# A change to a kernel

A Trainium2 kernel in raw Bass. Each change is traced through the code before it is run; then its result is given, and at the end why.

## The inputs

From the reference program:

~~~python
D_MODEL = 1024
BATCH = 1
SEQ = 128
DEPTH = 2
DEC_BATCH = 1
DEC_SEQ = 512
PAST_LEN = 128
GRID_W = 64
N_MIXERS = 2
N_A_LAYERS = (DEPTH + 1) // 2
N_B_LAYERS = DEPTH // 2
EXPAND = 2
D_INNER = EXPAND * D_MODEL
HYENA_ORDER = 2
FILTER_EMB = 33
FILTER_BANDS = (FILTER_EMB - 1) // 2
FILTER_HIDDEN = 64
DECAY_TARGET = 1e-2
FAST_DECAY_PCT = 0.3
SLOW_DECAY_PCT = 1.5
MIN_DECAY = math.log(DECAY_TARGET) / SLOW_DECAY_PCT
MAX_DECAY = math.log(DECAY_TARGET) / FAST_DECAY_PCT
HEAD_SIZE = 64
N_HEADS = D_INNER // HEAD_SIZE
DECAY_LORA = 64
ICLR_LORA = 64
N_SHIFT_MIX = 6
NORM_EPS = 1e-6
GN_EPS = 64e-5
kernel_name = "hyena_rwkv7_prefix_diffusion_step"
~~~

The reference program's inputs, by name, type and shape:

~~~text
x_prompt: float32 [1, 128, 1024]
x_sample: float32 [1, 512, 1024]
state_rwkv_fwd: float32 [1, 1, 32, 64, 64]
state_rwkv_bwd: float32 [1, 1, 32, 64, 64]
c: float32 [1, 1024]
c_ctx: float32 [1024]
ada_w: float32 [2, 1024, 3072]
ada_b: float32 [2, 3072]
norm_pre: float32 [2, 1024]
norm_post: float32 [2, 1024]
hy_w_in: float32 [1, 1024, 8192]
hy_b_in: float32 [1, 8192]
hy_conv_w: float32 [1, 3, 6144]
hy_conv_b: float32 [1, 6144]
hy_f_w1: float32 [1, 33, 64]
hy_f_b1: float32 [1, 64]
hy_f_w2: float32 [1, 64, 64]
hy_f_b2: float32 [1, 64]
hy_f_w3: float32 [1, 64, 64]
hy_f_b3: float32 [1, 64]
hy_f_freq: float32 [1, 64]
hy_f_w4: float32 [1, 64, 8192]
hy_fft_bias: float32 [1, 2, 2048]
hy_w_out: float32 [1, 2048, 1024]
hy_b_out: float32 [1, 1024]
rw_mu: float32 [1, 6, 1024]
rw_w_r: float32 [1, 1024, 2048]
rw_w_k: float32 [1, 1024, 2048]
rw_w_v: float32 [1, 1024, 2048]
rw_w_z: float32 [1, 1024, 2048]
rw_w0: float32 [1, 2, 2048]
rw_w1: float32 [1, 2, 1024, 64]
rw_w2: float32 [1, 2, 64, 2048]
rw_a0: float32 [1, 2, 2048]
rw_a1: float32 [1, 2, 1024, 64]
rw_a2: float32 [1, 2, 64, 2048]
rw_k_k: float32 [1, 2048]
rw_k_a: float32 [1, 2048]
rw_r_k: float32 [1, 2, 32, 64]
rw_gn_w: float32 [1, 2048]
rw_gn_b: float32 [1, 2048]
rw_w_o: float32 [1, 2048, 1024]
~~~

## The kernel

This version passes the check below. Parts that the changes do not touch are left out, as marked.

~~~python
import concourse.bass as bass
from concourse import mybir
from contextlib import ExitStack
import numpy as np
F32 = mybir.dt.float32
ALU = mybir.AluOpType
ACT = mybir.ActivationFunctionType
MUL, ADD, SUB = ALU.mult, ALU.add, ALU.subtract
P = 128
D = 1024
E = 2048
LS, LP = 512, 128
T = LS + LP
NT = T // P
# ... lines 15 to 20 left out
C = 64
NC = T // C
CS = LS // C
# ... lines 24 to 29 left out
TAB = {}
# ... lines 31 to 44 left out
        self.sem = stack.enter_context(nc.semaphore(name))
        self.name, self.marks, self.n, self.by = name, marks, 0, by
    def note(self, label):
        if not self.marks.get("counted"):
            self.marks[self.name, label] = self.n
    def per(self):
        return self.marks.get((self.name, "round"), 0)
    def did(self, ins, label=None):
        ins.then_inc(self.sem, self.by)
        self.n += self.by
        if not self.marks.get("counted"):
            self.marks[self.name, "round"] = max(self.n, self.per())
            if label is not None:
                self.marks[self.name, label] = self.n
        return ins
    def mark(self, label):
        return self.marks.get((self.name, label), 0)
    def now(self, label, i=None):
        return self.mark(label) if i is None else i * self.per() + (self.per() + self.mark(label))
    def before(self, label, i):
        return i * self.per() + self.mark(label)
# ... lines 66 to 71 left out
    def mm(out, lhsT, rhs, first=True, last=True):
        return nc.tensor.matmul(out, lhsT, rhs, start=first, stop=last)
    def stt(out, in0, scalar, in1, op0, op1):
        return nc.vector.scalar_tensor_tensor(out=out, in0=in0, scalar=scalar, in1=in1, op0=op0, op1=op1)
    def ts(out, in0, s1, s2, op0, op1=None):
        if op1 is None:
            return nc.vector.tensor_scalar(out, in0, s1, None, op0)
        return nc.vector.tensor_scalar(out, in0, s1, s2, op0, op1)
    def tt(out, a, b, op):
        return nc.vector.tensor_tensor(out, a, b, op)
    def act(out, in_, f, **kw):
        return nc.scalar.activation(out, in_, f, **kw)
    return mm, stt, ts, tt, act
def modulation(nc, A, G, M):
    mm, stt, ts, tt, act = make_ops(nc)
    ps, tab, col = G["ps"], G["tab"], G["col"]
    with ExitStack() as st:
        sb = lambda n, s: st.enter_context(nc.sbuf_tensor(n, s, F32))
# ... lines 90 to 92 left out
        RING = 3
# ... lines 94 to 183 left out
                def link(ins, label=None):
                    dv_.did(ins, label)
                    v.wait_ge(dv_.sem, dv_.here())
# ... lines 187 to 205 left out
    mm, stt, ts, tt, act = make_ops(nc)
    ps, tab = G["ps"], G["tab"]
    with ExitStack() as st:
        sb = lambda n, s: st.enter_context(nc.sbuf_tensor(f"{n}{l}", s, F32))
# ... lines 210 to 234 left out
                def link(ins, label=None):
                    dv_.did(ins, label)
                    v.wait_ge(dv_.sem, dv_.here())
# ... lines 238 to 254 left out
    mm, stt, ts, tt, act = make_ops(nc)
    ps, tab, fcol, hid = G["ps"], G["tab"], G["fcol"], G["hid"]
# ... lines 257 to 260 left out
        sb = lambda n, s: st.enter_context(nc.sbuf_tensor(n, s, F32))
# ... lines 262 to 284 left out
                def link(ins, label=None):
                    dv_.did(ins, label)
                    v.wait_ge(dv_.sem, dv_.here())
                for k in range(3):
                    v.wait_ge(pe_.sem, pe_.now(("mm", k)))
# ... lines 290 to 302 left out
def hyena_in(nc, A, G, M, hT):
    mm, stt, ts, tt, act = make_ops(nc)
    ps, tab, col = G["ps"], G["tab"], G["col"]
    w_v = A["hy_w_in"][0].rearrange("(k p) n -> p k n", p=P)
    pair = [ps[:, 2 * q:2 * q + 2, :].rearrange("p b n -> p (b n)") for q in range(4)]
    with ExitStack() as st:
        sb = lambda n, s: st.enter_context(nc.sbuf_tensor(n, s, F32))
# ... lines 310 to 319 left out
        s_z = st.enter_context(nc.semaphore("hy_pad_cleared"))
        pe_, ac_, dv_ = (Steps(nc, st, f"hyin_{n}", M) for n in ("pe", "act", "dve"))
        with nc.Block() as block:
# ... lines 323 to 345 left out
            def _(pe):
                ident = tab[:, TAB["ident"][0]:TAB["ident"][1]]
                pe_.start(pe)
                def transpose(s, i):
                    pe.wait_ge(dv_.sem, dv_.now(("conv", s), i))
                    pe.wait_ge(ac_.sem, ac_.before(("vt", s), i))
                    for j in range(NT):
                        src = cv[s][:, j // 2 + 2 * P * (j % 2):min(j // 2 + 2 * P * (j % 2) + 2 * P, LS):2] if j < 4 else cv[s][:, LS + 1:T + 1]
                        last = nc.tensor.transpose(pair[2 + s][:, j * P:(j + 1) * P], src, ident)
                    pe_.did(last, ("tr", s))
# ... lines 356 to 400 left out
                    def link(ins, label=None):
                        dv_.did(ins, label)
                        v.wait_ge(dv_.sem, dv_.here(i))
# ... lines 404 to 419 left out
def hyena_conv(nc, A, G, M):
    mm, stt, ts, tt, act = make_ops(nc)
    ps, hid = G["ps"], G["hid"]
    pair = [ps[:, 2 * q:2 * q + 2, :] for q in range(4)]
    w4_v = A["hy_f_w4"][0].rearrange("k (g n) -> k g n", g=4)
    JOBS = [("filt", 0, j) for j in range(NT)] + [("fix", 0)] + [("H", 0, q) for q in range(5)] + [("X", 0, q) for q in range(5)] \
        + [("filt", 1, j) for j in range(NT)] + [("fix", 1)] + [("inv", 0, q) for q in range(3)] \
        + [("H", 1, q) for q in range(5)] + [("X", 1, q) for q in range(5)] + [("inv", 1, q) for q in range(4)]
    slot = {job: n % 4 for n, job in enumerate(JOBS)}
    with ExitStack() as st:
        sb = lambda n, s: st.enter_context(nc.sbuf_tensor(n, s, F32))
# ... lines 431 to 438 left out
        H = sb("H", [P, 2, NT, CB])
        X = sb("X", [P, 2, NT, CB])
        Y = sb("Y", [P, 2, NT, CB])
# ... lines 442 to 449 left out
        s_l = {n: st.enter_context(nc.semaphore(f"conv_loaded_{n}")) for n in loads}
# ... lines 451 to 454 left out
        with nc.Block() as block:
# ... lines 456 to 482 left out
            def _(pe):
                pe_.start(pe)
                pe.wait_ge(s_dft, 16)
                with pe.Fori(0, NB) as i:
                    for n, job in enumerate(JOBS):
# ... lines 488 to 502 left out
                        elif kind in ("H", "X"):
                            m = job[2]
                            if kind == "H":
                                src = [hsd[:, 0, :, :], hsd[:, 1, :, :]]
                                pe.wait_ge(dv_.sem, dv_.now(("row0", o), i))
                            elif o == 0:
                                src = [vx[0][:, :, :]] * 2
                                if m == 0:
                                    pe.wait_ge(s_l["v"], i * 16 + 16)
                            else:
                                src = [vx[0][:, :, :]] * 2
# ... lines 514 to 557 left out
            def _(v):
                dv_.start(v)
                with v.Fori(0, NB) as i:
                    cnt = [0]
                    def link(ins, label=None):
                        dv_.did(ins, label)
                        v.wait_ge(dv_.sem, dv_.here(i))
# ... lines 565 to 588 left out
                    def spectrum(kind, o, dst):
                        if kind == "X" and o == 0:
                            v.wait_ge(pe_.sem, pe_.before(("inv", 1, 3), i))
                        for m in range(5):
                            job = (kind, o, m)
# ... lines 594 to 632 left out
                    for m in range(3):
                        job = ("inv", 0, m)
# ... lines 635 to 647 left out
                    for c4 in range(4):
                        job = ("inv", 1, c4)
                        v.wait_ge(pe_.sem, pe_.now(job, i))
                        q = pair[slot[job]]
                        dst = yout[:, c4, 0:LS].rearrange("p (t r) -> p r t", r=2)
# ... lines 653 to 655 left out
def out_proj(nc, A, G, M, l, w_dram):
    mm, stt, ts, tt, act = make_ops(nc)
    ps = G["ps"]
    HALF = D // 2
    RING = 6
    with ExitStack() as st:
        sb = lambda n, s: st.enter_context(nc.sbuf_tensor(f"{n}{l}", s, F32))
# ... lines 663 to 675 left out
        with nc.Block() as block:
            @block.sync
            def _(sp):
# ... lines 679 to 697 left out
                for j in range(NT):
                    sp.wait_ge(dv_.sem, dv_.now(("x", j)))
                    dst = A["x1_d"][j * P:(j + 1) * P, :] if l == 0 else (A["y_sample"][0, j * P:(j + 1) * P, :] if j < 4 else A["y_prompt"][0])
# ... lines 701 to 716 left out
                def link(ins, label=None):
                    dv_.did(ins, label)
                    v.wait_ge(dv_.sem, dv_.here())
# ... lines 720 to 745 left out
def rwkv_in(nc, A, G, M, hT):
    mm, stt, ts, tt, act = make_ops(nc)
    ps, col = G["ps"], G["col"]
# ... lines 749 to 752 left out
    U = 4
    with ExitStack() as st:
        sb = lambda n, s: st.enter_context(nc.sbuf_tensor(n, s, F32))
# ... lines 756 to 772 left out
        with nc.Block() as block:
# ... lines 774 to 789 left out
                def link(ins, label=None):
                    mx.did(ins, label)
                    v.wait_ge(mx.sem, mx.here())
# ... lines 793 to 821 left out
            def _(pe):
                pe.wait_ge(s_lw, 64)
                for n, b in enumerate(SEQ):
# ... lines 825 to 839 left out
                    with pe.Fori(0, ROUNDS) as i:
                        for u in range(U):
# ... lines 842 to 844 left out
                            else:
                                pe.wait_ge(ac_[b].sem, ac_[b].before(("out", u), i))
# ... lines 847 to 851 left out
            def _(a):
# ... lines 853 to 855 left out
                for bi, b in enumerate(BIG):
                    ac_[b].start(a)
                    with a.Fori(0, ROUNDS) as i:
                        for u in range(U):
                            a.wait_ge(pe_[b].sem, pe_[b].now(("proj", u), i))
                            if b == "z":
                                if u:
                                    a.wait_ge(dv_.sem, dv_.now(("z", u - 1), i))
                                else:
                                    a.wait_ge(dv_.sem, dv_.before(("z", U - 1), i))
# ... lines 866 to 870 left out
            def _(po):
                for u in range(U):
                    po.sem_inc(s_f[u], 1)
                for bi, b in enumerate(BIG):
                    with po.Fori(0, ROUNDS) as i:
                        for u in range(U):
# ... lines 877 to 880 left out
                            po.dma_start(A["rkvz_d"][bi, bass.ds(i * U * P + u * P, P), :], out[u][:, :]).then_inc(s_o[u], 16)
# ... lines 882 to 886 left out
def rwkv_scan(nc, A, G, M):
    mm, stt, ts, tt, act = make_ops(nc)
    ps, tab, col = G["ps"], G["tab"], G["col"]
    T_ = lambda n: tab[:, TAB[n][0]:TAB[n][1]]
    ident, heads, chunk = T_("ident"), T_("heads"), T_("chunk")
    between = T_("between").rearrange("p (l n) -> p l n", l=LEVELS)
    chosen = T_("chosen").rearrange("p (l n) -> p l n", l=LEVELS)
# ... lines 894 to 908 stand in the diff
    JOBS += [("TX", g, "act") for g in range(5)] + [("TA", g, "act") for g in range(5)]
    BANK = {(n, g): q % RING for q, (n, g, _) in enumerate(JOBS)}
    OWNER = {(n, g): e for n, g, e in JOBS}
    LORAS = [(1, 0), (1, 1), (0, 0), (0, 1)]
    LORA_AT = [(3, 1), (4, 0), (4, 1), (5, 0)]
# ... lines 914 to 921 stand in the diff
        r, k, v, z = (sb(f"e_{n}", [P, T]) for n in "rkvz")
        pcl, gpc = sb("e_pc", [P, 8]), sb("e_gpc", [P, 2])
        omka = sb("e_omka", [P, 1])
# ... lines 925 to 931 stand in the diff
        BDar = sb("BDar", [P, NU, 2, P])
        BDb, BDk = sb("BDb", [P, NU, P]), sb("BDk", [P, NU, P])
        M2T, Y = BDk[:, 0:NC, :], BDk[:, NC:NU, :]
        At, Bt, Kt = (sb(f"e_{n}t", [P, NU, P]) for n in "abk")
        V = sb("e_Vt", [P, NC, P])
        QA, AK = sb("QA", [P, NU, 2, P]), sb("AK", [P, NU, 2, P])
        Q, Arb, Aak, Ark = QA[:, :, 0, :], QA[:, :, 1, :], AK[:, :, 0, :], AK[:, :, 1, :]
        BDv, S_at = Q, Aak
        F = Q[:, NC:NU, :]
        M1, CT, TX = sb("M1", [P, NC, P]), sb("CT", [P, NC, P]), sb("TX", [P, NU, P])
        C_ = M1
        TA = At
        Sd = sb("Sd", [P, 4, P])
        S0, Sfin = sb("S0", [P, 2, P]), sb("Sfin", [P, 2, P])
        st0, stn = sb("st0", [P, 2, P]), sb("stn", [P, 2, P])
        names = ("r", "k", "v", "z", "w2", "a2", "st")
        s_l = {n: st.enter_context(nc.semaphore(f"scan_loaded_{n}")) for n in names}
# ... lines 949 to 952 left out
        s_z = st.enter_context(nc.semaphore("scan_cleared"))
        kinds = lambda what: {n: Steps(nc, st, f"scan_{what}_{n}", M) for n in ("pe", "act", "dve")}
        main, prep, post = kinds("main"), kinds("prep"), kinds("post")
        wide = ps[:, 6:8, :].rearrange("p b n -> p (b n)")
        half = lambda a, h: a[HALVES[h], :].rearrange("p (c t) -> p c t", t=C)
        def waits(eng):
            return lambda s, label, i: eng.wait_ge(s.sem, s.now(label, i))
# ... lines 960 to 968 left out
            eng.sem_inc(s.sem, n)
            s.n += n
# ... lines 971 to 981 stand in the diff
                def load_rest(j, i=None):
                    ch = bass.ds(j * P, P)
# ... lines 984 to 986 left out
                    sp.dma_start(v[:, :], rows[2, ch, :]).then_inc(s_l["v"], 16)
                    sp.dma_start(r[:, :], rows[0, ch, :]).then_inc(s_l["r"], 16)
                    for d, src in enumerate(("state_rwkv_fwd", "state_rwkv_bwd")):
                        state = A[src][0, 0].rearrange("h v k -> (h v) k")
                        for h in range(2):
                            sp.dma_start(st0[HALVES[h], d, HALVES[h]], state[bass.ds(j * P + 64 * h, 64), :]).then_inc(s_l["st"], 16)
                def body(i, has_post, has_prep):
# ... lines 994 to 997 left out
                    sp.dma_start(z[:, :], A["rkvz_d"][3, bass.ds(i * P, P), :]).then_inc(s_l["z"], 16)
# ... lines 999 to 1002 left out
                rounds(sp, body)
            @block.gpsimd
# ... lines 1005 to 1011 stand in the diff
                def store_y(i):
                    po.wait_ge(post["dve"].sem, post["dve"].now("y", i))
# ... lines 1014 to 1016 left out
                def body(i, has_post, has_prep):
                    if has_post:
                        store_y(i)
                    po.wait_ge(main["act"].sem, main["act"].now("stn", i))
                    for d, n in enumerate(("new_state_fwd", "new_state_bwd")):
                        rows = A[n][0, 0].rearrange("h v k -> (h v) k")
                        for h in range(2):
                            po.dma_start(rows[bass.ds(i * P + 64 * h, 64), :], stn[HALVES[h], d, HALVES[h]]).then_inc(s_n, 16)
# ... lines 1025 to 1029 left out
                po.wait_ge(s_n, 64 * KE)
            @block.tensor
            def _(pe):
# ... lines 1033 to 1039 stand in the diff
                    prep["pe"].did(mm(wide[:, LS:T], w_[HALVES[d], :], G[lo][HALVES[d], LS:T]), ("lora", q, d))
                def norms(j):
                    wait(prep["act"], "kk2", j)
                    mm(wide[:, 0:LS], heads, e2[1][:, 0:LS])
                    prep["pe"].did(mm(wide[:, LS:T], heads, e2[1][:, LS:T]), "ss")
                def states(j):
                    wait(prep["act"], "norm", j)
                    pe.wait_ge(s_l["st"], j * 64 + 64)
# ... lines 1048 to 1053 left out
                def body(i, has_post, has_prep):
                    j = i + 1
                    D_ = lambda label: wait(main["dve"], label, i)
                    A_ = lambda label: wait(main["act"], label, i)
                    def last_of(waits):
                        for e in ("dve", "act"):
                            labels = [label for owner, label in waits if owner == e]
                            if labels:
                                wait(main[e], max(labels, key=main[e].mark), i)
                    def job(n, g, units, fill, after=()):
                        after = list(after)
                        q = JOBS.index((n, g, OWNER[n, g]))
                        if q == 0:
                            pe.wait_ge(main["dve"].sem, main["dve"].before("O", i))
                            pe.wait_ge(main["act"].sem, main["act"].before("stn", i))
                        elif q >= RING:
# ... lines 1070 to 1095 stand in the diff
                    for g, cs in enumerate(chunks):
# ... lines 1097 to 1106 stand in the diff
                                head_sum(o, "mean")
                            else:
                                skip(pe, post["pe"], 2)
# ... lines 1110 to 1112 left out
                        if (lv, part) in LORA_AT and has_prep:
# ... lines 1114 to 1116 left out
                            else:
                                if has_post:
                                    wait(post["dve"], "varv", i)
                                else:
                                    wait(prep["act"], "S0", i)
                                pe.wait_ge(s_l["w2"], j * 16 + 16)
                                pe.wait_ge(s_l["a2"], j * 16 + 16)
# ... lines 1124 to 1126 left out
                            job(("T", lv), g, cs, lambda out, c: nc.tensor.transpose(out, F[:, c, :], ident),
                                (("dve", "F0" if lv == 1 else (("Z", lv - 1), g)),))
# ... lines 1129 to 1141 left out
                    for g, us in enumerate(GROUPS):
                        job("TA", g, us, lambda out, u: mm(out, At[:, u, :], Q[:, u, :]))
                    if has_prep:
# ... lines 1145 to 1188 stand in the diff
                    if has_prep:
                        states(j)
                pe.wait_ge(s_l["w2"], 16)
                pe.wait_ge(s_l["a2"], 16)
# ... lines 1193 to 1204 left out
                pe.wait_ge(main["dve"].sem, main["dve"].now("O", KE - 1))
# ... lines 1206 to 1209 left out
            def _(a):
# ... lines 1211 to 1214 left out
                def sigmoid(q, d, j):
                    wait(prep["pe"], ("lora", q, d), j)
                    wait(prep["dve"], "pcl", j)
                    dst = (ld, kd)[q][d]
# ... lines 1219 to 1223 left out
                def scaled_keys(j):
                    wait(prep["dve"], "pcl", j)
                    a.wait_ge(s_l["k"], j * 16 + 16)
                    prep["act"].did(act(kk[:, :], k[:, :], ACT.Copy, scale=pcl[:, 4:5]), "kx")
                    prep["act"].did(act(e2[1][:, :], k[:, :], ACT.Square, scale=pcl[:, 4:5]), "kk2")
                def exps(j):
                    for d in range(2):
                        wait(prep["dve"], ("c", d), j)
                        prep["act"].did(act(e2[d][:, :], e1[d][:, :], ACT.Exp, scale=DECAY_MAX))
                        prep["act"].did(act(e3[d][:, :], e3[d][:, :], ACT.Exp, scale=-DECAY_MAX))
                        a.wait_ge(prep["act"].sem, prep["act"].here(j))
                        prep["act"].did(act(e1[d][:, :], e1[d][:, :], ACT.Exp, scale=-DECAY_MAX), ("exp", d))
                def values(j):
# ... lines 1237 to 1242 stand in the diff
                def body(i, has_post, has_prep):
                    begin(main["act"], post["act"], prep["act"])
                    j = i + 1
                    def take(n, g, dst):
                        wait(main["pe"], (n, g), i)
                        size = dst.shape[1] * P
# ... lines 1249 to 1255 stand in the diff
                        take("XV", g, TX[:, GROUPS[g], :])
                    for g, (c0, n) in enumerate(G4):
                        take("CT", g, CT[:, c0:c0 + n, :])
                    if has_prep:
                        scaled_keys(j)
                    if not has_post:
                        skip(a, post["act"], 2)
# ... lines 1263 to 1269 stand in the diff
                            if has_post and (lv, part) == (2, 1):
                                wait(post["dve"], "varv", i)
                                post["act"].did(act(ostd[:, :], ostd[:, :], ACT.Sqrt), "gstd")
                            if has_prep and (lv, part) in LORA_AT:
                                sigmoid(*LORAS[LORA_AT.index((lv, part))], j)
                    for g, us in enumerate(GROUPS):
                        take("TX", g, TX[:, us, :])
                    for g, us in enumerate(GROUPS):
                        take("TA", g, TA[:, us, :])
                    if has_prep:
# ... lines 1280 to 1289 stand in the diff
                    sigmoid(q, d, 0)
                wait(prep["pe"], "ss", 0)
# ... lines 1292 to 1297 stand in the diff
                wait(post["dve"], "oc", KE)
                post["act"].did(act(osq[:, :], o[:, :], ACT.Square), "sq")
# ... lines 1300 to 1302 left out
            def _(v_):
                wait = waits(v_)
                for s in (main, prep, post):
                    s["dve"].start(v_)
                w0a0 = col[:, 2, 96:128].rearrange("p (q k) -> p q k", k=KE)
# ... lines 1308 to 1314 stand in the diff
                        v_.wait_ge(s["dve"].sem, s["dve"].here(i))
                    return link
# ... lines 1317 to 1332 left out
                def keys(j):
# ... lines 1334 to 1340 left out
                    v_.wait_ge(prep["dve"].sem, prep["dve"].here(j))
# ... lines 1342 to 1347 left out
                def key_dir(j, d):
# ... lines 1349 to 1353 left out
                    v_.wait_ge(s_l["k"], j * 16 + 16)
                    link(tt(kd[d][:, :], kd[d][:, :], k[:, :], MUL), "kd")
                    yield
                    if d == 0:
                        link(ts(kr[:, :], kd[d][:, :], pcl[:, 6:7], None, MUL))
# ... lines 1359 to 1387 stand in the diff
                    post["dve"].did(vec.tensor_copy(gpc[:, :], column(rest[:, 6:8, :], i - 1)))
                    link(stt(o[:, :], wide[:, 0:T], -1.0 / 64, o[:, :], MUL, ADD), "oc")
# ... lines 1390 to 1396 left out
                def norm_scale(i):
                    link = linker(post, i)
                    v_.wait_ge(post["dve"].sem, post["dve"].here(i))
                    link(tt(o[:, :], o[:, :], ostd[:, :], MUL))
                    link(ts(o[:, :], o[:, :], gpc[:, 0:1], gpc[:, 1:2], MUL, ADD))
                def norm_out(i):
                    linker(post, i)(tt(o[:, :], o[:, :], bon[:, :], ADD))
                    v_.wait_ge(s_l["z"], i * 16)
# ... lines 1405 to 1410 left out
                def body(i, has_post, has_prep):
                    begin(main["dve"], post["dve"], prep["dve"])
                    j = i + 1
                    md = main["dve"]
# ... lines 1415 to 1425 stand in the diff
                        return slice(c0, c0 + cnt), ps[:, BANK[n, g], 0:cnt * P].rearrange("p (c n) -> p c n", c=cnt)
# ... lines 1427 to 1435 stand in the diff
                        md.did(tt(C_[:, cs, :], Q[:, cs, :], F[:, cs, :], ADD), ("C", g))
                    for g, cs in enumerate(groups):
                        v_.wait_ge(md.sem, md.now(("C", g), i))
                        md.did(tt(F[:, cs, :], C_[:, cs, :], wide_mask(between[:, 0, :], cs.stop - cs.start), MUL), ("F", g))
                    for g, cs in enumerate(groups):
                        v_.wait_ge(md.sem, md.now(("F", g), i))
                        md.did(tt(F[:, cs, :], F[:, cs, :], wide_mask(ident, cs.stop - cs.start), ADD), "F0")
                    v_.wait_ge(md.sem, md.here(i))
                    wait(main["pe"], ("CT", 2), i)
# ... lines 1445 to 1448 left out
                    for lv in range(1, LEVELS):
                        for g in range(3):
                            cs, src = product(("T", lv), g)
                            md.did(tt(M2T[:, cs, :], src, wide_mask(chosen[:, lv, :], src.shape[1]), MUL), (("T", lv), g))
                            cs, src = product(("Y", lv), g)
# ... lines 1454 to 1456 left out
                        for g in range(3):
                            cs, src = product(("Z", lv), g)
                            md.did(tt(F[:, cs, :], F[:, cs, :], src, ADD), (("Z", lv), g))
                            if lv < LEVELS - 1 and g:
                                v_.wait_ge(md.sem, md.now((("Z", lv), g - 1), i))
                                choose(lv + 1, g - 1)
                        v_.wait_ge(md.sem, md.here(i))
# ... lines 1464 to 1471 left out
                    for d in range(2):
                        for g, (c0, cnt) in enumerate(G4):
                            us = slice(d * NC + c0, d * NC + c0 + cnt)
# ... lines 1475 to 1481 left out
                    later = key_steps(j) if has_prep else iter(())
                    wait(main["act"], ("TX", 4), i)
                    for n, chains in enumerate(STEPS):
                        slot = {(s, d): q for q, (s, d, m, cs) in enumerate(chains)}
                        for s, d, m, cs in chains:
# ... lines 1487 to 1489 left out
                            if m == 0:
                                wait(prep["act"], "S0", i)
                            state = S0[:, d, :] if m == 0 else S_at[:, u, :]
# ... lines 1493 to 1518 stand in the diff
                        for h in range(2):
# ... lines 1520 to 1536 stand in the diff
                norm_var(KE)
                norm_rstd(KE, 0)
# ... lines 1539 to 1549 left out
def program(nc, A, M):
    with ExitStack() as st:
        G = {}
        G["ps"] = st.enter_context(nc.psum_tensor("ps", [P, 8, 512], F32))
# ... lines 1554 to 1557 left out
        with ExitStack() as s1:
            G["hid"] = s1.enter_context(nc.sbuf_tensor("hid", [HID, T], F32))
# ... lines 1560 to 1634 left out
~~~

## The check

Each version is built for the chip and then run in the instruction-level simulator with its race detector on. The run must end, and the outputs must be finite and agree with the reference within bounds. A version can fail by a data race, a semaphore race, a deadlock, NaN or inf, wrong values, a read of memory that it has not written, or a refusal by the build. The simulator fills memory that was never written with NaN and refuses most reads of bytes that still belong to an earlier tile. The race detector takes semaphore waits and drains, with what follows from them, as order. Queue order serves between TensorE's matmuls and transposes, except in the row-tile case below; on another engine it does not order a compute instruction's write after an earlier compute instruction's read, whatever the distance. It also counts as data races, when nothing orders them, two engines on one PSUM bank and 32-partition quadrant, reads included; two matmuls from different row tiles of one tiling mode into one bank and quadrant; and two Pool instructions in which different Q7 cores both read or both write the same 16 partitions, the cores being counted from each operand's start partition. A wait on an engine's compute instruction covers its earlier compute instructions. Most reads of SBUF or PSUM bytes last written under another tensor's name are refused, padding included.

## Change 1, to the kernel above

~~~diff
--- before.py
+++ after.py
@@ -894,15 +894,15 @@
     HALVES = (slice(0, 64), slice(64, 128))
     NU = 2 * NC
     GROUPS = [slice(4 * g, 4 * g + 4) for g in range(NU // 4)]
-    PAIRS = [slice(2 * p, 2 * p + 2) for p in range(NU // 2)]
     G4 = [(0, 4), (4, 4), (8, 2)]
+    SIDES = [slice(d * NC + c0, d * NC + c0 + n) for d in range(2) for c0, n in G4]
+    side_of = lambda u: [u < us.stop for us in SIDES].index(True)
     RING = 6
     JOBS = [("V", g, "act") for g in range(3)]
-    JOBS += [(n, g, "act") for n in ("tk", "ta") for g in range(5)]
-    JOBS += [(n, p, "dve") for p in range(10) for n in ("Mb", "Mk")]
+    JOBS += [(n, g, "act") for n in ("tb", "tk", "ta") for g in range(5)]
+    JOBS += [(n, g, "dve") for g in range(6) for n in ("Mb", "Mk")]
     JOBS += [("XV", g, "act") for g in range(3)] + [("CT", g, "act") for g in range(3)]
-    FILL = {(1, 0): [("tb", 0)], (1, 1): [("tb", 1)], (2, 0): [("tb", 2)], (2, 1): [("tb", 3)],
-            (3, 0): [("tb", 4)], (3, 1): [("XV", 3)], (4, 0): [("XV", 4)]}
+    FILL = {(2, 0): [("XV", 3)], (2, 1): [("XV", 4)]}
     for lv in range(1, LEVELS):
         JOBS += [((n, lv), g, "dve") for g in range(3) for n in "TY"] + [(n, g, "act") for n, g in FILL.get((lv, 0), [])]
         JOBS += [(("Z", lv), g, "dve") for g in range(3)] + [(n, g, "act") for n, g in FILL.get((lv, 1), [])]
@@ -914,8 +914,12 @@
     unit = lambda d, c: d * NC + c
     CHAINS = [("s", 0, list(range(CS)), 0), ("s", 1, list(range(CS - 1, -1, -1)), 0),
               ("p", 0, list(range(CS, NC)), 0), ("p", 1, list(range(NC - 1, CS - 1, -1)), 2)]
-    UB = {("s", 0): 0, ("s", 1): 1, ("p", 0): 4, ("p", 1): 4}
-    SB = {("s", 0): 2, ("s", 1): 3, ("p", 0): 5, ("p", 1): 5}
+    UB = {("s", 0): (3, 0), ("s", 1): (3, 1), ("p", 0): (3, 2), ("p", 1): (3, 2)}
+    SB = {("s", 0): (4, 0), ("s", 1): (5, 0), ("p", 0): (5, 1), ("p", 1): (5, 1)}
+    place = lambda ps, at: ps[:, at[0], at[1] * P:(at[1] + 1) * P]
+    O_QUOTA = 4
+    has_u = lambda s, m: not (s == "p" and m == 0)
+    has_s = lambda s, m: not (s == "s" and m == CS - 1)
     STEPS = [[(s, d, n - at, cs) for s, d, cs, at in CHAINS if 0 <= n - at < len(cs)] for n in range(CS)]
     with ExitStack() as st:
         sb = lambda n, s: st.enter_context(nc.sbuf_tensor(n, s, F32))
@@ -925,7 +929,9 @@
         lw2, la2 = sb("e_w2", [P, P]), sb("e_a2", [P, P])
         two = lambda n: [sb(f"e_{n}{d}", [P, T]) for d in range(2)]
         ld, kd = two("ld"), two("kd")
-        e1, e2, e3 = two("e1"), two("e2"), two("e3")
+        decays = sb("e_decays", [P, 2, 2, T])
+        e3, e1 = ([decays[:, q, d, :] for d in range(2)] for q in range(2))
+        e2 = two("e2")
         kk, kr, bon, o = (sb(f"e_{n}", [P, T]) for n in ("kk", "kr", "bon", "o"))
         osq, ostd = e3
         pcd = sb("e_pcd", [P, NU])
@@ -971,11 +977,11 @@
         with nc.Block() as block:
             @block.sync
             def _(sp):
-                sp.wait_ge(s_z, 5)
+                sp.wait_ge(s_z, 6)
                 def load_keys(j):
                     ch = bass.ds(j * P, P)
                     rows = A["rkvz_d"]
-                    sp.wait_ge(prep["dve"].sem, prep["dve"].before("BDr", j))
+                    sp.wait_ge(prep["dve"].sem, prep["dve"].before("ar", j))
                     sp.dma_start(k[:, :], rows[1, ch, :]).then_inc(s_l["k"], 16)
                     for n, src, dst in (("w2", "rw_w2", lw2), ("a2", "rw_a2", la2)):
                         sp.dma_start(dst[:, :], A[src][0].rearrange("z r e -> (z r) e")[:, ch]).then_inc(s_l[n], 16)
@@ -1005,7 +1011,7 @@
             def _(po):
                 for a in (BDar[:, :, :, :].rearrange("p c q n -> p (c q n)"), BDb[:, :, :].rearrange("p c n -> p (c n)"),
                           BDk[:, :, :].rearrange("p c n -> p (c n)"), st0[:, :, :].rearrange("p c n -> p (c n)"),
-                          QA[:, :, :, :].rearrange("p c q n -> p (c q n)")):
+                          QA[:, :, :, :].rearrange("p c q n -> p (c q n)"), AK[:, :, :, :].rearrange("p c q n -> p (c q n)")):
                     nc.gpsimd.memset(a, 0.0).then_inc(s_z, 1)
                 po.sem_inc(s_fy, 1)
                 po.sem_inc(s_fn, 1)
@@ -1033,7 +1039,7 @@
                 wait = waits(pe)
                 for s in (main, prep, post):
                     s["pe"].start(pe)
-                pe.wait_ge(s_z, 5)
+                pe.wait_ge(s_z, 6)
                 def lora(q, d, j):
                     w_, lo = ((lw2, "wlo"), (la2, "alo"))[q]
                     mm(wide[:, 0:LS], w_[HALVES[d], :], G[lo][HALVES[d], 0:LS])
@@ -1070,26 +1076,25 @@
                             pn, pg, owner = JOBS[q - RING]
                             after.append((owner, (pn, pg)))
                         last_of(after)
-                        width = 256 if n in ("Mb", "Mk") else P
+                        width = P
                         for c, u in enumerate(range(units.start, units.stop)):
                             last = fill(ps[:, BANK[n, g], c * width:(c + 1) * width], u)
                         main["pe"].did(last, (n, g))
                     wait(prep["act"], "BDv", i)
                     for g, (c0, n) in enumerate(G4):
                         job("V", g, slice(c0, c0 + n), lambda out, u: nc.tensor.transpose(out, BDv[:, u, :], ident))
-                    wait(prep["dve"], "BDbk", i)
-                    for n, src in (("tk", BDk[:, :, :]), ("ta", BDar[:, :, 0, :])):
-                        if n == "ta":
-                            wait(prep["dve"], "BDa", i)
+                    for n, src in (("tb", BDb[:, :, :]), ("tk", BDk[:, :, :]), ("ta", BDar[:, :, 0, :])):
+                        wait(prep["act"], {"tb": "BDb", "tk": "BDk", "ta": "BDa"}[n], i)
                         for g, us in enumerate(GROUPS):
                             job(n, g, us, lambda out, u, src=src: nc.tensor.transpose(out, src[:, u, :], ident))
-                    wait(prep["dve"], "BDr", i)
-                    for p, us in enumerate(PAIRS):
-                        job("Mb", p, us, lambda out, u: mm(out, BDb[:, u, :], BDar[:, u, :, :].rearrange("p q n -> p (q n)")))
-                        job("Mk", p, us, lambda out, u: mm(out, BDk[:, u, :], BDar[:, u, :, :].rearrange("p q n -> p (q n)")))
+                    wait(prep["dve"], "ar", i)
+                    both = lambda u: decays[:, :, u // NC, u % NC * C:(u % NC + 1) * C]
+                    for g, us in enumerate(SIDES):
+                        job("Mb", g, us, lambda out, u: mm(out, BDb[:, u, :], both(u)))
+                        job("Mk", g, us, lambda out, u: mm(out, BDk[:, u, :], both(u)))
                     def scores_v(g):
                         job("XV", g, GROUPS[g], lambda out, u: mm(out, Aak[:, u, :], V[:, u % NC, :]),
-                            (("act", ("V", 2)), ("dve", ("Mk", 2 * g + 1))))
+                            (("act", ("V", 2)), ("dve", ("Mk", side_of(4 * g + 3)))))
                     for g in range(3):
                         scores_v(g)
                     chunks = [slice(c0, c0 + n) for c0, n in G4]
@@ -1097,10 +1102,7 @@
                         job("CT", g, cs, lambda out, c: nc.tensor.transpose(out, C_[:, c, :], ident), (("dve", ("C", g)),))
                     def fill(lv, part):
                         for n, g in FILL.get((lv, part), []):
-                            if n == "tb":
-                                job(n, g, GROUPS[g], lambda out, u: nc.tensor.transpose(out, BDb[:, u, :], ident))
-                            else:
-                                scores_v(g)
+                            scores_v(g)
                         if (lv, part) == (1, 1):
                             if has_post:
                                 wait(prep["act"], "S0", i)
@@ -1145,44 +1147,50 @@
                         wait(post["dve"], "bonus", i)
                         norms(j)
                     A_(("TA", 4))
+                    terms = []
                     for n, chains in enumerate(STEPS):
                         for s, d, m, cs in chains:
-                            if m == 0 and s == "p":
-                                continue
+                            c, u = cs[m], unit(d, cs[m])
+                            terms.append((0, c, V[:, c, :], Ark[:, u, :]))
+                            terms.append((0 if m == 0 and s == "p" else 2 * n + 1, c, TX[:, u, :], Arb[:, u, :]))
                             if m:
-                                D_(("S", s, d, m - 1))
-                            state = S0[:, d, :] if m == 0 else S_at[:, unit(d, cs[m]), :]
-                            main["pe"].did(mm(ps[:, UB[s, d], 0:P], TA[:, unit(d, cs[m]), :], state), ("U", s, d, m))
+                                terms.append((2 * n, c, S_at[:, u, :], BDar[:, u, 1, :]))
+                            elif s == "s":
+                                terms.append((0, c, S0[:, d, :], BDar[:, u, 1, :]))
+                    terms.sort(key=lambda x: x[0])
+                    opened, left = set(), [x[1] // 4 for x in terms]
+                    def o_terms(now, most):
+                        while terms and terms[0][0] <= now and most:
+                            _, c, a, b = terms.pop(0)
+                            left.pop(0)
+                            bank = c // 4
+                            last = mm(ps[:, bank, (c % 4) * P:(c % 4 + 1) * P], a, b, bank not in opened, bank not in left)
+                            opened.add(bank)
+                            most -= 1
+                            if bank not in left:
+                                main["pe"].did(last, ("O", bank))
+                    wait(prep["act"], "BDr", i)
+                    for n, chains in enumerate(STEPS):
+                        if n:
+                            D_([("S", s, d, m) for s, d, m, cs in STEPS[n - 1] if has_s(s, m)][-1])
                         for s, d, m, cs in chains:
-                            if s == "s" and m == CS - 1:
-                                continue
-                            if m == 0 and (s, d) == ("p", 1):
-                                D_(("S", "p", 0, 1))
-                            mm(ps[:, SB[s, d], 0:P], Kt[:, unit(d, cs[m]), :], V[:, cs[m], :], True, False)
-                        for s, d, m, cs in chains:
-                            if s == "s" and m == CS - 1:
-                                continue
-                            if not (m == 0 and s == "p"):
+                            if has_u(s, m):
+                                state = S0[:, d, :] if m == 0 else S_at[:, unit(d, cs[m]), :]
+                                main["pe"].did(mm(place(ps, UB[s, d]), TA[:, unit(d, cs[m]), :], state), ("U", s, d, m))
+                        new = [(s, d, m, cs) for s, d, m, cs in chains if has_s(s, m)]
+                        banks = [SB[s, d][0] for s, d, _, _ in new]
+                        for q, (s, d, m, cs) in enumerate(new):
+                            mm(place(ps, SB[s, d]), Kt[:, unit(d, cs[m]), :], V[:, cs[m], :], banks[q] not in banks[:q], False)
+                        o_terms(2 * n, O_QUOTA)
+                        for q, (s, d, m, cs) in enumerate(new):
+                            if has_u(s, m):
                                 D_(("U", s, d, m))
-                            last = mm(ps[:, SB[s, d], 0:P], Bt[:, unit(d, cs[m]), :], TX[:, unit(d, cs[m]), :], False, True)
+                            last = mm(place(ps, SB[s, d]), Bt[:, unit(d, cs[m]), :], TX[:, unit(d, cs[m]), :], False, banks[q] not in banks[q + 1:])
                             main["pe"].did(last, ("S", s, d, m))
-                    for g, (c0, n) in enumerate(G4):
-                        last_of((("dve", ("U", "s", 1, CS - 1)), ("dve", ("S", "p", 1, 1))))
-                        for c in range(c0, c0 + n):
-                            out = ps[:, g, (c - c0) * P:(c - c0 + 1) * P]
-                            terms = []
-                            for d in range(2):
-                                u = unit(d, c)
-                                first = [cs[0] for s, dd, cs, _ in CHAINS if dd == d and c in cs][0] == c
-                                if not first:
-                                    terms.append((S_at[:, u, :], BDar[:, u, 1, :]))
-                                elif c < CS:
-                                    terms.append((S0[:, d, :], BDar[:, u, 1, :]))
-                                terms.append((TX[:, u, :], Arb[:, u, :]))
-                                terms.append((V[:, c, :], Ark[:, u, :]))
-                            for q, (a, b) in enumerate(terms):
-                                last = mm(out, a, b, q == 0, q == len(terms) - 1)
-                        main["pe"].did(last, ("O", g))
+                        if n == CS - 1:
+                            last_of((("dve", ("U", "s", 1, CS - 1)), ("dve", ("S", "p", 1, 1))))
+                        o_terms(2 * n + 1, O_QUOTA)
+                    o_terms(2 * CS, len(terms))
                     for d in range(2):
                         last = nc.tensor.transpose(ps[:, 5, d * P:(d + 1) * P], Sfin[:, d, :], ident)
                     main["pe"].did(last, "stn")
@@ -1237,6 +1245,18 @@
                     a.wait_ge(s_l["v"], j * 16 + 16)
                     for h in range(2):
                         prep["act"].did(act(BDv[HALVES[h], 0:NC, HALVES[h]], half(v, h), ACT.Copy), "BDv")
+                def expand(label, dst, src, after, j):
+                    for d in range(2):
+                        wait(prep["dve"], (after, d), j)
+                        us = slice(d * NC, (d + 1) * NC)
+                        for h in range(2):
+                            prep["act"].did(act(dst[HALVES[h], us, HALVES[h]], src(d, h), ACT.Copy), label)
+                def blocks(j):
+                    expand("BDb", BDb, lambda d, h: half(ld[d], h), "bk", j)
+                    expand("BDk", BDk, lambda d, h: half(kd[d], h), "bk", j)
+                    expand("BDa", BDar[:, :, 0, :], lambda d, h: half(e3[d], h), "a", j)
+                def blocks_r(j):
+                    expand("BDr", BDar[:, :, 1, :], lambda d, h: half(e1[d], h), "r", j)
                 def states(j):
                     wait(prep["pe"], "S0", j)
                     prep["act"].did(act(flat(S0[:, :, :]), ps[:, 6, 0:2 * P], ACT.Copy), "S0")
@@ -1249,7 +1269,7 @@
                         main["act"].did(act(dst, ps[:, BANK[n, g], 0:size].rearrange("p (c n) -> p c n", n=P), ACT.Copy), (n, g))
                     for g, (c0, n) in enumerate(G4):
                         take("V", g, V[:, c0:c0 + n, :])
-                    for n, dst in (("tk", Kt), ("ta", At)):
+                    for n, dst in (("tb", Bt), ("tk", Kt), ("ta", At)):
                         for g, us in enumerate(GROUPS):
                             take(n, g, dst[:, us, :])
                     for g in range(3):
@@ -1263,7 +1283,7 @@
                     for lv in range(1, LEVELS):
                         for part in range(2):
                             for n, g in FILL.get((lv, part), []):
-                                take(n, g, {"tb": Bt, "XV": TX}[n][:, GROUPS[g], :])
+                                take(n, g, TX[:, GROUPS[g], :])
                             if has_post and (lv, part) == (1, 1):
                                 wait(post["dve"], "oc", i)
                                 post["act"].did(act(osq[:, :], o[:, :], ACT.Square), "sq")
@@ -1280,10 +1300,12 @@
                         norm(j)
                         exps(j)
                         values(j)
+                        blocks(j)
                     wait(main["pe"], "stn", i)
                     a.wait_ge(s_fn, i + 1)
                     main["act"].did(act(flat(stn[:, :, :]), ps[:, 5, 0:2 * P], ACT.Copy), "stn")
                     if has_prep:
+                        blocks_r(j)
                         states(j)
                 scaled_keys(0)
                 for q, d in LORAS:
@@ -1292,6 +1314,8 @@
                 prep["act"].did(act(kr[:, :], wide[:, 0:T], ACT.Sqrt), "norm")
                 exps(0)
                 values(0)
+                blocks(0)
+                blocks_r(0)
                 states(0)
                 rounds(a, body)
                 begin(post["act"])
@@ -1308,7 +1332,7 @@
                 rest = col[:, 3, :].rearrange("p (q k) -> p q k", k=KE)
                 vec = nc.vector
                 column = lambda a, j: a[:, :, bass.ds(j, 1)].rearrange("p s o -> p (s o)")
-                v_.wait_ge(s_z, 5)
+                v_.wait_ge(s_z, 6)
                 def linker(s, i):
                     def link(ins, label=None):
                         s["dve"].did(ins, label)
@@ -1359,29 +1383,20 @@
                     else:
                         link(stt(kr[:, :], kd[d][:, :], pcl[:, 7:8], kr[:, :], MUL, ADD))
                     yield
-                def blocks_bk(j):
+                def tilde(j):
+                    v_.wait_ge(s_l["r"], j * 16 + 16)
                     for d in range(2):
                         wait(prep["act"], ("exp", d), j)
                         end = e1[d][:, :].rearrange("p (c t) -> p c t", t=C)[:, :, (C - 1 if d == 0 else 0)]
                         prep["dve"].did(vec.tensor_copy(pcd[:, d * NC:(d + 1) * NC], end))
-                        us = slice(d * NC, (d + 1) * NC)
-                        for h in range(2):
-                            hh = HALVES[h]
-                            prep["dve"].did(tt(BDb[hh, us, hh], half(ld[d], h), half(e2[d], h), MUL))
-                            prep["dve"].did(tt(BDk[hh, us, hh], half(kd[d], h), half(e2[d], h), MUL), "BDbk")
-                def blocks_a(j):
+                        prep["dve"].did(tt(ld[d][:, :], ld[d][:, :], e2[d][:, :], MUL))
+                        prep["dve"].did(tt(kd[d][:, :], kd[d][:, :], e2[d][:, :], MUL), ("bk", d))
                     for d in range(2):
-                        us = slice(d * NC, (d + 1) * NC)
-                        for h in range(2):
-                            hh = HALVES[h]
-                            prep["dve"].did(stt(BDar[hh, us, 0, hh], half(kk, h), -1.0, half(e3[d], h), MUL, MUL), "BDa")
-                def blocks_r(j):
-                    v_.wait_ge(s_l["r"], j * 16 + 16)
+                        prep["dve"].did(stt(e3[d][:, :], kk[:, :], -1.0, e3[d][:, :], MUL, MUL), ("a", d))
+                    wait(prep["dve"], ("bk", 1), j)
                     for d in range(2):
-                        us = slice(d * NC, (d + 1) * NC)
-                        for h in range(2):
-                            hh = HALVES[h]
-                            prep["dve"].did(tt(BDar[hh, us, 1, hh], half(r, h), half(e1[d], h), MUL), "BDr")
+                        prep["dve"].did(tt(e1[d][:, :], r[:, :], e1[d][:, :], MUL), ("r", d))
+                    prep["dve"].note("ar")
                 def norm_mean(i):
                     link = linker(post, i)
                     wait(post["pe"], "mean", i)
@@ -1415,11 +1430,15 @@
                     link = linker(main, i)
                     def wide_mask(m, n):
                         return m.rearrange("p (o n) -> p o n", o=1).to_broadcast([P, n, m.shape[1]])
-                    def take_scores(n, p, us):
-                        wait(main["pe"], (n, p), i)
-                        dst = {"Mb": QA, "Mk": AK}[n][:, us, :, :].rearrange("p c q n -> p c (q n)")
-                        src = ps[:, BANK[n, p], :].rearrange("p (c n) -> p c n", c=2)
-                        md.did(tt(dst, src, wide_mask(T_(("mk_f", "mk_b")[us.start // NC]), 2), MUL), (n, p))
+                    def take_scores(n, g, us):
+                        wait(main["pe"], (n, g), i)
+                        cnt = us.stop - us.start
+                        mask = T_(("mk_f", "mk_b")[us.start // NC]).rearrange("p (q n) -> p q n", q=2)
+                        for h in range(2):
+                            hh = HALVES[h]
+                            src = ps[hh, BANK[n, g], 0:cnt * P].rearrange("p (c q t) -> p c q t", c=cnt, q=2)
+                            m = mask[hh, :, hh].rearrange("p (o q) t -> p o q t", o=1).to_broadcast([C, cnt, 2, C])
+                            md.did(tt({"Mb": QA, "Mk": AK}[n][hh, us, :, hh], src, m, MUL), (n, g))
                     def product(n, g):
                         wait(main["pe"], (n, g), i)
                         c0, cnt = G4[g]
@@ -1427,9 +1446,9 @@
                     def choose(lv, g):
                         cs = slice(G4[g][0], G4[g][0] + G4[g][1])
                         md.did(tt(M1[:, cs, :], F[:, cs, :], wide_mask(chosen[:, lv, :], G4[g][1]), MUL), ("M1", lv, g))
-                    for p, us in enumerate(PAIRS):
-                        take_scores("Mb", p, us)
-                        take_scores("Mk", p, us)
+                    for g, us in enumerate(SIDES):
+                        take_scores("Mb", g, us)
+                        take_scores("Mk", g, us)
                     v_.wait_ge(md.sem, md.here(i))
                     groups = [slice(c0, c0 + n) for c0, n in G4]
                     for g, cs in enumerate(groups):
@@ -1493,26 +1512,27 @@
                             md.did(ts(Sd[:, slot[s, d], :], state, pcd[:, u:u + 1], None, MUL))
                         for s, d, m, cs in chains:
                             u = unit(d, cs[m])
-                            if m == 0 and s == "p":
+                            if not has_u(s, m):
                                 continue
-                            wait(main["pe"], ("U", s, d, m), i)
-                            md.did(tt(TX[:, u, :], ps[:, UB[s, d], 0:P], TX[:, u, :], ADD), ("U", s, d, m))
+                            wait(main["pe"], [("U", s2, d2, m2) for s2, d2, m2, _ in chains if has_u(s2, m2)][-1], i)
+                            md.did(tt(TX[:, u, :], place(ps, UB[s, d]), TX[:, u, :], ADD), ("U", s, d, m))
                         for s, d, m, cs in chains:
                             u = unit(d, cs[m])
                             if s == "s" and m == CS - 1:
                                 continue
-                            wait(main["pe"], ("S", s, d, m), i)
+                            wait(main["pe"], [("S", s2, d2, m2) for s2, d2, m2, _ in chains
+                                              if has_s(s2, m2) and SB[s2, d2][0] == SB[s, d][0]][-1], i)
                             nxt = S_at[:, unit(d, cs[m + 1]), :] if m + 1 < len(cs) else Sfin[:, d, :]
                             if m == 0 and s == "p":
-                                link(ts(nxt, ps[:, SB[s, d], 0:P], pcd[:, u:u + 1], None, MUL), ("S", s, d, m))
+                                link(ts(nxt, place(ps, SB[s, d]), pcd[:, u:u + 1], None, MUL), ("S", s, d, m))
                             else:
-                                link(stt(nxt, ps[:, SB[s, d], 0:P], pcd[:, u:u + 1], Sd[:, slot[s, d], :], MUL, ADD), ("S", s, d, m))
+                                link(stt(nxt, place(ps, SB[s, d]), pcd[:, u:u + 1], Sd[:, slot[s, d], :], MUL, ADD), ("S", s, d, m))
+                        next(later, None)
                         next(later, None)
                     for _ in later:
                         pass
                     if has_prep:
-                        blocks_bk(j)
-                        blocks_a(j)
+                        tilde(j)
                     v_.wait_ge(s_fy, i + 1)
                     for g, (c0, n) in enumerate(G4):
                         wait(main["pe"], ("O", g), i)
@@ -1520,17 +1540,13 @@
                             dst = o[HALVES[h], c0 * C:(c0 + n) * C].rearrange("p (c t) -> p c t", t=C)
                             src = ps[HALVES[h], g, 0:n * P].rearrange("p (c t) -> p c t", c=n)[:, :, HALVES[h]]
                             md.did(vec.tensor_copy(dst, src), "O")
-                    if has_prep:
-                        blocks_r(j)
                 POST_STEPS = 9
                 columns(0)
                 sums(0, 0)
                 sums(0, 1)
                 for _ in key_steps(0):
                     pass
-                blocks_bk(0)
-                blocks_a(0)
-                blocks_r(0)
+                tilde(0)
                 rounds(v_, body)
                 begin(post["dve"])
                 norm_mean(KE)
~~~

### Trace

1. Hunks in order.
 - Tables: `PAIRS` goes; `SIDES` gives six unit groups. `tb` jobs move to the front, `Mb`/`Mk` become six jobs each, `FILL` keeps only XV 3 and 4.
 - `UB`/`SB` become (bank, slot): U in bank 3, S in banks 4 and 5; `O_QUOTA`, `has_u`, `has_s` are new.
 - `decays` [P,2,2,T] replaces e1 and e3.
 - sp, pe and v waits on `s_z` go from 5 to 6; Pool also clears AK. `load_keys` waits "ar".
 - PE: `width` is P; tb/tk/ta wait on ACT labels; Mb/Mk take `decays` as moving operand; the scan interleaves O terms into banks 0-2.
 - ACT: `expand`, `blocks`, `blocks_r` fill BDb, BDk, BDar. DVE: `tilde`, split `take_scores`, new waits for U and S.

2. Scores. `both(u)` is `decays[:, :, u // NC, ...]`, [128,2,64], 128 columns. The generator binds q=0 to e3 (the a side) and q=1 to e1 (the r side), the q order of BDar. BDb is block-diagonal, so row (h,s) sums only head h's channels: row half h holds that head's a and r products. The take writes `QA[hh, us, :, hh]` with `mask[hh, :, hh]`. Shapes: source [64,cnt,2,64], broadcast mask [64,cnt,2,64], destination the same, three free dims, one PSUM input, both SBUF operands starting at partition 0 or 64 together. Slots: cnt 4 fills 512 fp32, one bank. The moving operand keeps two free dims against a flat output with equal element counts; this remains a small build question.

3. Are off-diagonal blocks still zero, since the mask used to write them? QA was already cleared; AK is now in the memset list, with increment six, and PE and DVE wait for six. Later writers: S_at gets Kt-by-V and Bt-by-TX products plus Sd; all the factors are block-diagonal (st0 was cleared too), so its off-diagonals are zero. F, M2T and Y are likewise block-diagonal. BDv writes diagonals only. No NaN enters. The six memsets all start at partition 0, and the cores keep their own partitions.

4. Job bookkeeping. SIDES stops are 4, 8, 10, 14, 18, 20. XV g=0..4 ends at units 3, 7, 11, 15, 19, so `side_of` gives 0, 1, 3, 4, 5, each the last Mk needed. Both halves carry the label, and the mark keeps the second. PE issue order V, tb, tk, ta, (Mb,Mk)×6, XV 0-2, CT matches JOBS, as do the ACT takes and DVE takes. XV 3 and 4 at level 2 match in all three places.

5. tilde on DVE. For each d: copy pcd from the e1 end column, `ld*=e2`, `kd*=e2` ("bk",d); then e3; then `wait(prep["dve"], ("bk", 1), j)`; then `e1 = r*e1`. Does the e1 write race with the earlier pcd read on the same engine? The wait on bk 1 covers both copies. pcd itself was read by Sd and S; the last S `link` waits on the DVE semaphore, covering them. key_dir's visible read of kd is linked. e2 and e3 come from ACT before label ("exp",d), which is waited.

6. blocks on ACT. It copies ld, kd, e3 after ("bk",d) and ("a",d). The next writer of ld and kd is `sigmoid` on ACT itself, where queue order does not serve. It waits for `prep["pe"]` lora; PE issues that after waiting BDb, BDk and BDa, so ACT to PE to ACT closes it. osq is e3[0]: its ACT write waits "oc", which follows "mean" on PE, which follows both the BDa wait and the Mb reads of e3. e1 read by `blocks_r`: the next e1 value is formed from the next sigmoid's output; a wait on that ACT instruction covers the earlier copies. The `sums` lines are left out. Mb's PE reads of decays precede the DVE takes, so later DVE writes are ordered.

7. Write-after-read on the targets. BDb and BDar q=0 are last read by tb, Mb, ta; BDk also serves M2T and Y, read through level jobs. `blocks(j)` follows the TA takes, which wait later PE work, and "bk" follows the DVE writes. BDar q=1 is read by O terms; `blocks_r` comes after the "stn" wait. Ordered.

8. Scan banks. Entry: the last ten jobs are ACT's, so the last owners of all six banks are ACT; `A_(("TA", 4))` covers them. n=0: U s0, s1 at bank 3 slots 0, 1; p0 has none. DVE reads only after the last U of the step. S: s0 starts bank 4; s1 starts bank 5; p0 goes into bank 5 with start False. The Trainium skill's PSUM page says `first_mm` clears the whole bank's bits in the written quadrants, so p0 overwrites, then Bt accumulates in all three. DVE waits the last S in that bank, so PE is not in bank 5 during the read. n=1: `D_` of S p 0 0, the last DVE S, covers U and S reads. n=3: p1 m=1 uses (3,2), long free of p0. n=7: no new S, so only bank 3 is written.

9. O terms. Could a later start wipe a partial sum? `opened` gives start to the first matmul of each bank only, M=128, so all quadrants clear; other columns overwrite at first write, then add. Readiness: level 2n uses S_at written in step n-1, waited at entry; level 2n+1 uses TX after its U was waited. At n=7 s has no S, and `last_of` waits U s 1 7. p's m=0 TX is final after the ACT takes, so level 0 is right. Term counts match the old ones: each unit gives Ark, Arb and, except p m=0, one state term. The final `o_terms(2 * CS, len(terms))` empties the list; each bank marks ("O", bank) once. The old DVE wait on ("O", g) still finds it.

10. Deadlock? ACT blocks waits tilde; tilde waits exps, earlier on ACT, and r's load. Once past `A_(("TA", 4))`, PE's scan needs only DVE and `BDr` of round i, issued before. `later` advances twice per step; PE issues norms before the scan. Lines 984-986, 994-997 and 999-1002 of the loads are left out.

11. Counters. tilde runs once in the prologue and once in the body with the same count; `note("ar")` sits on the last r write. blocks and blocks_r keep the same order in both. "ar" orders r's reload behind tilde's read; whether tilde was its last reader rests on left-out lines.

12. Forecast: no failing line was found. The riskiest access is the ACT copies against sigmoid's next write of ld, closed by PE's waits on BDb/BDk/BDa before lora. Residual doubt lies with the three-dim moving operand and left-out load waits.

Verdict before the run: it passes the check (chance of passing: 77 in 100).

### Result

The version passed the check.

## Why change 1 passed

A near version failed with a data race:

~~~text
PsumBankConflict: PSUM bank conflict (core 0): DVE READ(ps) and the earlier PE WRITE(ps) both use PSUM bank 3, partitions 0-31, and nothing orders them: the earlier instruction is PE instruction #3585 and engine DVE is only synchronized with PE instructions through #3583.
Prior Instruction I-4154 :  PE Matmult out=[dt.float32@ps_set+1664:[[4096, 128], [1, 128]]] in=[dt.float32@e_Vt_set:[[1280, 128], [1, 128]], dt.float32@e_kt_set:[[2560, 128], [1, 128]]] start_tensor_calc=True stop_tensor_calc=False tile_size=(128, 128) tile_position=(0, 0) 
[cut]
~~~

From that version to this one:

~~~diff
--- before.py
+++ after.py
@@ -915,8 +915,10 @@
     CHAINS = [("s", 0, list(range(CS)), 0), ("s", 1, list(range(CS - 1, -1, -1)), 0),
               ("p", 0, list(range(CS, NC)), 0), ("p", 1, list(range(NC - 1, CS - 1, -1)), 2)]
-    UB = {("s", 0): (3, 0), ("s", 1): (4, 0), ("p", 0): (5, 0), ("p", 1): (5, 0)}
-    SB = {("s", 0): (3, 1), ("s", 1): (4, 1), ("p", 0): (5, 1), ("p", 1): (5, 1)}
+    UB = {("s", 0): (3, 0), ("s", 1): (3, 1), ("p", 0): (3, 2), ("p", 1): (3, 2)}
+    SB = {("s", 0): (4, 0), ("s", 1): (5, 0), ("p", 0): (5, 1), ("p", 1): (5, 1)}
     place = lambda ps, at: ps[:, at[0], at[1] * P:(at[1] + 1) * P]
     O_QUOTA = 4
+    has_u = lambda s, m: not (s == "p" and m == 0)
+    has_s = lambda s, m: not (s == "s" and m == CS - 1)
     STEPS = [[(s, d, n - at, cs) for s, d, cs, at in CHAINS if 0 <= n - at < len(cs)] for n in range(CS)]
     with ExitStack() as st:
@@ -1157,40 +1159,37 @@
                                 terms.append((0, c, S0[:, d, :], BDar[:, u, 1, :]))
                     terms.sort(key=lambda x: x[0])
-                    opened, left = set(), [x[1] for x in terms]
+                    opened, left = set(), [x[1] // 4 for x in terms]
                     def o_terms(now, most):
                         while terms and terms[0][0] <= now and most:
                             _, c, a, b = terms.pop(0)
                             left.pop(0)
-                            last = mm(ps[:, c // 4, (c % 4) * P:(c % 4 + 1) * P], a, b, c not in opened, c not in left)
-                            opened.add(c)
+                            bank = c // 4
+                            last = mm(ps[:, bank, (c % 4) * P:(c % 4 + 1) * P], a, b, bank not in opened, bank not in left)
+                            opened.add(bank)
                             most -= 1
-                            if c // 4 not in [x // 4 for x in left]:
-                                main["pe"].did(last, ("O", c // 4))
+                            if bank not in left:
+                                main["pe"].did(last, ("O", bank))
                     wait(prep["act"], "BDr", i)
                     for n, chains in enumerate(STEPS):
+                        if n:
+                            D_([("S", s, d, m) for s, d, m, cs in STEPS[n - 1] if has_s(s, m)][-1])
                         for s, d, m, cs in chains:
-                            if m == 0 and s == "p":
-                                continue
-                            if m:
-                                D_(("S", s, d, m - 1))
-                            state = S0[:, d, :] if m == 0 else S_at[:, unit(d, cs[m]), :]
-                            main["pe"].did(mm(place(ps, UB[s, d]), TA[:, unit(d, cs[m]), :], state), ("U", s, d, m))
-                        for s, d, m, cs in chains:
-                            if s == "s" and m == CS - 1:
-                                continue
-                            if m == 0 and (s, d) == ("p", 1):
-                                D_(("S", "p", 0, 1))
-                            mm(place(ps, SB[s, d]), Kt[:, unit(d, cs[m]), :], V[:, cs[m], :], True, False)
+                            if has_u(s, m):
+                                state = S0[:, d, :] if m == 0 else S_at[:, unit(d, cs[m]), :]
+                                main["pe"].did(mm(place(ps, UB[s, d]), TA[:, unit(d, cs[m]), :], state), ("U", s, d, m))
+                        new = [(s, d, m, cs) for s, d, m, cs in chains if has_s(s, m)]
+                        banks = [SB[s, d][0] for s, d, _, _ in new]
+                        for q, (s, d, m, cs) in enumerate(new):
+                            mm(place(ps, SB[s, d]), Kt[:, unit(d, cs[m]), :], V[:, cs[m], :], banks[q] not in banks[:q], False)
                         o_terms(2 * n, O_QUOTA)
-                        for s, d, m, cs in chains:
-                            if s == "s" and m == CS - 1:
-                                continue
-                            if not (m == 0 and s == "p"):
+                        for q, (s, d, m, cs) in enumerate(new):
+                            if has_u(s, m):
                                 D_(("U", s, d, m))
-                            last = mm(place(ps, SB[s, d]), Bt[:, unit(d, cs[m]), :], TX[:, unit(d, cs[m]), :], False, True)
+                            last = mm(place(ps, SB[s, d]), Bt[:, unit(d, cs[m]), :], TX[:, unit(d, cs[m]), :], False, banks[q] not in banks[q + 1:])
                             main["pe"].did(last, ("S", s, d, m))
+                        if n == CS - 1:
+                            last_of((("dve", ("U", "s", 1, CS - 1)), ("dve", ("S", "p", 1, 1))))
                         o_terms(2 * n + 1, O_QUOTA)
                     o_terms(2 * CS, len(terms))
-                    last_of((("dve", ("U", "s", 1, CS - 1)), ("dve", ("S", "p", 1, 1))))
                     for d in range(2):
                         last = nc.tensor.transpose(ps[:, 5, d * P:(d + 1) * P], Sfin[:, d, :], ident)
@@ -1514,7 +1513,7 @@
                         for s, d, m, cs in chains:
                             u = unit(d, cs[m])
-                            if m == 0 and s == "p":
+                            if not has_u(s, m):
                                 continue
-                            wait(main["pe"], ("U", s, d, m), i)
+                            wait(main["pe"], [("U", s2, d2, m2) for s2, d2, m2, _ in chains if has_u(s2, m2)][-1], i)
                             md.did(tt(TX[:, u, :], place(ps, UB[s, d]), TX[:, u, :], ADD), ("U", s, d, m))
                         for s, d, m, cs in chains:
@@ -1522,5 +1521,6 @@
                             if s == "s" and m == CS - 1:
                                 continue
-                            wait(main["pe"], ("S", s, d, m), i)
+                            wait(main["pe"], [("S", s2, d2, m2) for s2, d2, m2, _ in chains
+                                              if has_s(s2, m2) and SB[s2, d2][0] == SB[s, d][0]][-1], i)
                             nxt = S_at[:, unit(d, cs[m + 1]), :] if m + 1 < len(cs) else Sfin[:, d, :]
                             if m == 0 and s == "p":
~~~

The scan was the likeliest place to break, because PE fills PSUM ahead while DVE drains it. The near version kept chain s 0's U at (3, 0) and its S at (3, 1).

In the message, `ps_set+1664` is 3·512+128, bank 3 slot 1, and the operands are `e_Vt` and `e_kt` with `start_tensor_calc=True`. So PE #3585 is the Kt-by-V matmul that opens S for s 0. The DVE read is likely the U add: its wait on `("U", s, d, m)` reached #3583, and PE had gone on into the same bank. The DVE instruction is not printed.

Now `UB` holds only bank 3 and `SB` only banks 4 and 5, so Kt no longer enters the bank that DVE reads for U. Chains still share banks, so DVE waits for the step's last U, and for the last S of the bank it reads. The next U waits `D_([("S", s, d, m) ...][-1])`, a DVE instruction behind every U and S read of the step.

The deciding rule, in the check and in the Trainium skill's PSUM page, goes by bank and 32-partition quadrant, not address. Start flags follow the bank: p's matmul in bank 5 has start False, so it does not clear s 1's bits.

The trace in hindsight. The forecast was right. Step 8 decided it: "DVE reads only after the last U of the step", "DVE waits the last S in that bank", and the step-to-step `D_`, with U in bank 3 and S in 4 and 5. Step 8's "only bank 3 is written" at n=7 holds among banks 3 to 5, since O terms still go to banks 0 and 1 there. Step 12 named another access as riskiest, but step 8 had already closed the bank risk that the near version's run shows. The pass settles step 2's build doubt about the moving operand and, for the simulator, step 12's about load waits. Step 6's route from sigmoid to the next e1, and step 11's "tilde was its last reader", rested on left-out lines. No run on a chip is shown: not run.

To carry over. When PSUM slots are repacked so that several chains share a bank, check for each reader that it waits for the last write issued to that bank before the writer next waits for that reader, and that, of accumulation groups open at once in the bank, only the first carries the start flag.
